# A change to a kernel

A Trainium2 kernel in raw Bass. Each change is traced through the code before it is run; then its result is given, and at the end why.

## The inputs

From the reference program:

~~~python
D_MODEL = 1024
BATCH = 1
SEQ = 512
DEPTH = 1
CHUNK = 128
RET_HEADS = 4
RET_DK = 128
RET_DV = 256
RET_QK_W = RET_HEADS * RET_DK
RET_V_W = RET_HEADS * RET_DV
SGU_GROUPS = 4
SGU_W = 1024
SGU_GW = SGU_W // SGU_GROUPS
D_FF = 2816
CONV_W = 3
ROPE_BASE = 10000.0
EPS = 1e-6
IN_SPLITS = (RET_QK_W, RET_QK_W, RET_V_W, RET_V_W, SGU_W, SGU_W, D_MODEL, D_MODEL)
IN_W = sum(IN_SPLITS)
HEAD_DIM = 64
A_HEADS = 8
A_KV_HEADS = 2
IDX_HEADS = 8
IDX_DIM = 64
TOPK_MAX = 256
B_HEADS = 8
B_KV_HEADS = 2
WINDOW = 128
Q_BLOCK = 128
D_FF_2 = 4 * D_MODEL
ROPE_THETA = 10000.0
RMS_EPS = 1e-6
LN_EPS = 1e-6
A_Q = A_HEADS * HEAD_DIM
A_KV = A_KV_HEADS * HEAD_DIM
IDX_Q = IDX_HEADS * IDX_DIM
B_Q = B_HEADS * HEAD_DIM
B_KV = B_KV_HEADS * HEAD_DIM
SPLIT_SIZES = (A_Q, A_KV, A_KV, IDX_Q, IDX_DIM, IDX_HEADS, B_Q, B_KV, B_KV, D_MODEL, D_MODEL)
D_IN = sum(SPLIT_SIZES)
_drawn_inputs = setup_inputs
def setup_inputs(seed=0):
    out = dict(first_inputs(seed))
    for name, value in second_inputs(seed + 1).items():
        if name != "x":
            out[name + "_2"] = value
    return out
def setup_inputs(seed=0):
    import zlib
    import numpy as np
    out = dict(_drawn_inputs(seed))
    spreads = {}
    factors = {'sgu_ln_b': 3.733,
     'b_spatial': 4.121,
     'conv_b': 3.042,
     'attn_norm_w_2': 8.0,
     'idx_k_norm_w_2': 8.0,
     'idx_k_norm_b_2': 8.0,
     'sinks_2': 41.012,
     'mlp_norm_w_2': 4.093,
     'final_norm_w_2': 8.05}
    for name, (base, spread) in spreads.items():
        noise = np.random.default_rng([zlib.crc32(name.encode()), seed]).standard_normal(out[name].shape)
        drawn = base * np.exp(spread * noise) if base else spread * noise
        out[name] = __import__('jax').numpy.asarray(drawn.astype(out[name].dtype))
    for name, factor in factors.items():
        out[name] = (out[name] * factor).astype(out[name].dtype)
    return out
~~~

## The kernel

This version passes the check below. Parts that the changes do not touch are left out, as marked.

~~~python
import concourse.bass as bass
from concourse import mybir
from contextlib import ExitStack
P = 128
D = 1024
S = 512
NT = S // P
KT = D // P
RET_H, RET_DK, RET_DV = 4, 128, 256
SGU_G = 4
FF = 2816
FB = FF // P
FF2 = 4096
HD = 64
HEADS, KV_HEADS = 8, 2
TOPK = min(256, S // 4)
EPS = 1e-6
NEG = -1.0e30
LOWEST = -3.0e38
STRIP = (2 * NT - 1) * P
IN1_G = 2 * RET_H * RET_DK + RET_H * RET_DV
IN1_U = IN1_G + RET_H * RET_DV
# ... lines 23 to 31 left out
IB_W = IN2_BQ - IN2_IQ2
PAIRS = 2 * NT * HEADS
TILE = [0, 1, 2, 3, 3, 2, 1, 0]
HEAD = [0, 4, 1, 5, 2, 6, 3, 7]
GA_IN = 7
GA_PARTS = 4 * (KT - GA_IN)
PARTS = [2 + 4 * n for n in range(GA_PARTS)] + [23 + n * 11 // 13 for n in range(13)] + [34, 34, 35]
A_T_AT = [2, 3, 4, 5, 6]
def part_of(n):
    if n < GA_PARTS:
        return 0, GA_IN + n // 4, n % 4, 4
    n -= GA_PARTS
    return 1, n // 2, n % 2, 2
def pair(kind, p):
    return [(kind, 2 * p), (kind, 2 * p + 1)] if 0 <= p < PAIRS // 2 else []
def attention_steps():
    steps = []
    for p in range(PAIRS // 2 + 4):
        step = []
# ... lines 51 to 57 left out
        if p > 4 * NT + 4 and p % 4 == 3:
            step.append(("o_split", p // 4 - 1))
        step += [("a_T", n) for n, at in enumerate(A_T_AT) if at == p]
        step += [("part", n) for n, at in enumerate(PARTS) if at == p]
        steps.append(step)
    return steps
def in_order(rank):
    return [e for step in ATTENTION for e in sorted(step, key=rank)]
def later(kind, ranks):
    steps = [[] for _ in range(len(ATTENTION) + 1)]
    for p, step in enumerate(ATTENTION):
        for e in sorted(step, key=lambda e: ranks[p % 2].get(e[0], 4)):
            steps[p + (e[0] == kind)].append(e)
    return [e for p, step in enumerate(steps)
            for e in sorted(step, key=lambda e: 3 if e[0] == kind else ranks[p % 2].get(e[0], 4))]
def has_ticket(kind, n):
    if kind == "part":
        return part_of(n)[2] == part_of(n)[3] - 1
    return kind not in ("values", "sums", "o_split")
ATTENTION = attention_steps()
EVENTS = [e for step in ATTENTION for e in step]
ACT_EVENTS = in_order(lambda e: {"logits": 0, "probs_T": 1, "out_T": 2, "o_split": 4}.get(e[0], 3))
DVE_EVENTS = later("out_T", {0: {"logits": 0, "probs_T": 1, "sums": 2}, 1: {"probs_T": 0, "sums": 1, "logits": 2}})
TICKETED = [e for e in EVENTS if has_ticket(*e)]
RETENTION = [("scores", 0), ("scores", 1), ("values", 0), ("scores", 2), ("values", 1),
             ("scores", 3), ("values", 2), ("values", 3)]
TICKETS = [("h1", 8), ("qkvg", 8), ("conv_cols", 1), ("spatial_T", 1), ("vg", 12), ("qk_T", 8), ("g_end", 4), ("ret", 24), ("sv", 8),
# ... lines 85 to 90 left out
UNITS = [("qkvg", 12), ("sv", 4), ("u", 4), ("a_ret", 4), ("y_ret", 4), ("a_sgu", 4), ("y_sgu", 4),
# ... lines 92 to 94 left out
def starts(parts):
    at, out = 0, {}
    for name, n in parts:
        out[name] = at
        at += n
    return out, at
T0, N_TICKETS = starts(TICKETS)
ROTATING, COLUMN_BANK, VALUES_BANK = 5, 5, 6
PROBS_B, PROBS_A = 8, 8
LATE_COLUMNS = ((1, KT - 2), (1, KT - 1))
def banks():
    out, rotating = [], 0
    for t in range(N_TICKETS):
        n = t - T0["attention"]
        if not 0 <= n < len(TICKETED):
            out.append(t % 8)
        elif TICKETED[n][0] == "part" and part_of(TICKETED[n][1])[:2] not in LATE_COLUMNS:
            out.append(COLUMN_BANK)
        else:
            out.append(rotating % ROTATING)
            rotating += 1
    return out
BANK = banks()
TURN = [BANK[:t].count(BANK[t]) for t in range(N_TICKETS)]
U0, N_UNITS = starts(UNITS)
UNIT = 2048
GIVEN = [0, *range(U0["out1"], N_UNITS)]
JOINT = {phase: U0[phase] + n - 2 for phase, n in (("out1", 4), ("down1", FB // 2), ("out2", 4))}
NEXT = {"out1": "up1", "down1": "kv_iq", "out2": "up2"}
def slot_tables():
    slot, free = {u: u % 2 for u in range(N_UNITS)}, {u: u for u in range(N_UNITS)}
    for phase, u in JOINT.items():
        slot[u], slot[u + 1] = (phase, 0), u % 2
        free[u], free[u + 1] = u - 1, u
        if phase in NEXT:
            slot[u + 2], slot[u + 3] = (u + 1) % 2, (phase, 1)
            free[u + 2], free[u + 3], free[u + 4] = u + 1, u + 1, u + 3
    return slot, free
SLOT, FREE = slot_tables()
def raw_count(u):
    return 32 * (u // 2 + u % 2)
def hi_count(u):
    return sum((v in GIVEN) == (u in GIVEN) for v in range(u + 1))
def event(kind, n):
    return T0["attention"] + TICKETED.index((kind, n))
def column_ticket(which, c):
    return event("part", next(n for n in range(len(PARTS)) if part_of(n)[:2] == (which, c) and has_ticket("part", n)))
B_KV = [T0["b_kv_0"], T0["b_kv_0"] + 1, T0["b_kv_1"], T0["b_kv_1"] + 1]
G_B = [T0["g_b_0"], T0["g_b_1"], T0["g_b_2"]] + [T0["g_b_3"] + n for n in range(5)]
G_A = [T0["g_a"] + c for c in range(GA_IN)] + [column_ticket(0, c) for c in range(GA_IN, KT)]
Y_B = [column_ticket(1, c) for c in range(KT)]
OTB_AT = 40
HI_AT = {1: U0["y_b"], GA_PARTS + 1: U0["y_b"] + 1, GA_PARTS + 9: U0["y_a"]}
def completion_order():
    order = list(range(N_TICKETS))
    for phase, h in (("out1", "h2"), ("down1", "h3"), ("out2", "h4")):
        o, h, k = T0[phase], T0[h], T0["kv_iq"]
        after = [o, o + 1, o + 2, o + 3, o + 4, h, h + 1, o + 5, o + 6, h + 2, h + 3, o + 7]
        if phase == "down1":
            after += [k, h + 4, h + 5, k + 1, h + 6, h + 7, k + 2, k + 3]
        for n, t in enumerate(after):
            order[t] = o + n
    return order
ORDER = completion_order()
FF2_Q = FF2 // 1024
PRODUCTS = ("A11 B11", "A12 B21", "S1 T1", "S2 T2", "S4 B22", "S3 T3", "A22 T4")
LOADS = ("B11", "B21", "B12", "B22")
CHAIN = {0: "a", 1: "b", 2: "c", 3: "a", 4: "c", 5: "a", 6: "a"}
OPENS = (0, 1, 2)
TO_X = ((0, 0), (0, 0), (2, 1), (0, 1), (0, 1), (2, 1), (2, 0))
VECTOR_LOW = 2
def second_mlp():
    up = [[("up", q, j) for j in range(4)] for q in range(FF2_Q)]
    down = [[("down", q, n) for n in range(7)] for q in range(FF2_Q)]
    out = up[0][2:] + up[1]
    for q in range(2, FF2_Q):
        out += down[q - 2] + up[q]
    return out + down[FF2_Q - 2] + down[FF2_Q - 1]
STREAM = second_mlp()
START = [STREAM.index(("down", q, 0)) for q in range(FF2_Q)]
RAW_SLOTS, W_SLOTS, A_SLOTS = 5, 3, 3
def low_count(v):
    by_vector = [kind == "down" and n == VECTOR_LOW for kind, _, n in STREAM]
    return by_vector[v], by_vector[:v + 1].count(by_vector[v])
def raw_places():
    free = [(None, s) for s in range(RAW_SLOTS)]
    place, turn, after, used = {}, {}, {}, [0] * RAW_SLOTS
    for v, (kind, q, j) in enumerate(STREAM):
        names = [j] if kind == "up" else LOADS if j == 0 else ()
        for name in names:
            freed, s = free.pop(0)
            used[s] += 1
            place[kind, q, name], turn[kind, q, name], after[kind, q, name] = s, used[s], freed
        if kind == "up":
            free.append((v, place[kind, q, j]))
        elif j >= 3:
            free.append((v, place[kind, q, {3: "B11", 4: "B22", 5: "B12", 6: "B21"}[j]]))
    return place, turn, after
PLACE, RAW_TURN, RAW_AFTER = raw_places()
HELD = {"B11": "B11", "B21": "B21", "B12": "B12", "B22": "B22", "T1": "B11", "T2": "B11", "T3": "B12", "T4": "B21"}
ADDS = ("T1", "T2", "T3", "T4")
TOKEN_SUMS = ("S3", "S1", "S2", "S4")
def tail_banks():
    out = []
    for kind, q, j in STREAM:
        for k in range(2):
            if kind == "up":
                out.append(2 + (2 * j + k) % 4)
            else:
                out.append({"a": 6 * (q % 2), "b": 2, "c": 4}[CHAIN[j]] + k)
    return out
TAIL_BANK = tail_banks()
class Count:
    def __init__(self, engine, sem):
        self.engine, self.sem, self.n = engine, sem, 0
    def up(self, instruction):
        instruction.then_inc(self.sem, 1)
        self.n += 1
    def wait(self):
        if self.n:
            self.engine.wait_ge(self.sem, self.n)
    def take(self, n=1):
        self.n += n
        self.engine.wait_ge(self.sem, self.n)
def two_blocks(nc: bass.Bass, a, out: bass.AP):
    f32 = mybir.dt.float32
    f32r = mybir.dt.float32r
    ALU = mybir.AluOpType
    ACT = mybir.ActivationFunctionType
    ctx = ExitStack()
    with ctx:
        BASE = (nc.sbuf_base + 31) // 32 * 32
        KB = 1024
        def at(name, shape, offset, dt=f32):
            return nc.alloc_sbuf_tensor_at(name, shape, dt, offset=int(BASE + offset))
# ... lines 230 to 245 left out
        A = small0 + 3776 + 832
# ... lines 247 to 336 left out
        tail_lo3 = at("tail_lo3", [P, UNIT], A + 32 * KB, f32r)
        a_hi = at("a_hi", [P, A_SLOTS, 4, S // 2], A + 64 * KB, f32r)
        a_lo = at("a_lo", [P, A_SLOTS, 4, S // 2], A + 76 * KB, f32r)
        s3 = at("s3", [P, 4, S // 2], 96 * KB)
        spare_at = {"out1": ((80, 88), (64, 72)), "down1": ((0, 8), (16, 24)), "out2": ((16, 24), (48, 56))}
        spare = {(phase, n): [at(f"{part}_{phase}_{n}", [P, UNIT], A + k * KB, f32r)
                              for part, k in zip(("spare_hi", "spare_lo"), pair)]
                 for phase, pairs in spare_at.items() for n, pair in enumerate(pairs)}
        def tail_raw_of(v):
            kind, q, j = STREAM[v]
            name = j if kind == "up" else HELD[PRODUCTS[j].split()[1]]
            return tail_raw[PLACE[kind, q, name]]
        def tail_slot(v):
            s = U0["up2"] % 2
            return [(w_hi[:, s, :], w_lo[:, s, :]), (tail_hi3[:, :], tail_lo3[:, :]),
                    (w_hi[:, 1 - s, :], w_lo[:, 1 - s, :])][v % W_SLOTS]
        def tokens_of(q, name):
            if name == "S3":
                return s3[:, :, :]
            k, t = {"A11": (0, 0), "S2": (0, 0), "A12": (1, 0), "S4": (1, 0), "A21": (0, 1), "S1": (0, 1),
                    "A22": (1, 1)}[name]
            return f2[q % 2][:, 4 * k:4 * k + 4, t * S // 2:(t + 1) * S // 2]
        def probs_of(s):
            return probs_b[:, s % PROBS_B, :] if s < NT * HEADS else probs_a[:, s % PROBS_A, :]
        def slot_of(u):
            s = SLOT[u]
            return (w_hi[:, s, :], w_lo[:, s, :]) if s in (0, 1) else [tile[:, :] for tile in spare[s]]
        ps = ctx.enter_context(nc.psum_tensor("ps", [P, 8, S], f32))
        def sem(name):
            return ctx.enter_context(nc.semaphore(name))
# ... lines 367 to 440 left out
        def bank(t):
            return ps[:, BANK[t], :]
        def await_psum(engine, t, i=0):
            engine.wait_ge(psum_ready, i * 8 + (ORDER[t] + 1))
        def await_evacuated(engine, t, i=0):
            engine.wait_ge(evacuated[BANK[t]], i + (TURN[t] + 1))
        def await_loaded(engine, kind, q, name):
            engine.wait_ge(tail_loaded[PLACE[kind, q, name]], 32 * RAW_TURN[kind, q, name])
        def await_low(engine, v):
            by_vector, n = low_count(v)
            engine.wait_ge(tail_low[by_vector], n)
        block = ctx.enter_context(nc.Block())
        @block.sync
        def _(sp):
            def load(u, src, k, i=0, per=0):
                if u >= 2 or per:
                    sp.wait_ge(unit_split, i * (2 * per) + 2 * (u - 1))
                if len(src.shape) == 4:
                    dst = raw[:, u % 2, :].rearrange("p (k h n) -> p k h n", k=k, h=2)
                    parts = [(dst[:, :, h, :], src[:, :, h, :]) for h in range(2)]
                else:
                    dst = raw[:, u % 2, 0:k * src.shape[2]].rearrange("p (k n) -> p k n", k=k)
                    parts = [(dst[:, h:h + k // 2, :], src[:, h:h + k // 2, :]) for h in (0, k // 2)]
                for h, (part, of) in enumerate(parts):
                    sp.dma_start(part, of).then_inc(raw_loaded[u % 2] if u or per else first_loaded[h], 16)
            def load_heads(u, src):
                sp.wait_ge(unit_split, 2 * (u - 1))
                dst = raw[:, u % 2, :].rearrange("p (k n) -> p k n", k=4)
                for g in range(KV_HEADS):
                    of = src[g * 4 * HD:(g + 1) * 4 * HD, :].rearrange("(k p) n -> p k n", p=HD)
                    sp.dma_start(dst[g * HD:(g + 1) * HD, :, :], of).then_inc(raw_loaded[u % 2], 16)
            def load_x(t):
                sp.dma_start(x[:, t, :], a["x"][0, t * P:(t + 1) * P, :]).then_inc(x_loaded[t], 16)
            load_x(0)
            load_x(1)
            def rows(name):
                return a[name].rearrange("(k p) n -> p k n", p=P)
            def wide(name, c, n=512):
                w = rows(name)
                return [w[:, h * 4:h * 4 + 4, c:c + n] for h in range(2)]
# ... lines 481 to 495 left out
            sp.dma_start(conv_rows[:, 3, :], a["conv_b"].rearrange("(j c) -> j c", c=P)).then_inc(tables_loaded, 16)
            for h, src in enumerate(wide("w_in", 512)):
                load(u + 2 + h, src, 4)
            with sp.Fori(1, 3) as i:
# ... lines 500 to 502 left out
            for b in range(2):
                for h, src in enumerate(wide("w_in", IN1_SV + b * 512)):
                    load(U0["sv"] + 2 * b + h, src, 4)
            def narrow(phase, name, c, n=4):
                for j in range(n):
                    load(U0[phase] + j, rows(name)[:, :, c + j * 256:c + j * 256 + 256], KT)
# ... lines 509 to 513 left out
            def long(phase, name, n, row0=0):
                w = rows(name)
                with sp.Fori(0, n // 2) as i:
                    for j in range(2):
                        load(U0[phase] + j, w[:, bass.ds(i * 4 + (row0 + 2 * j), 2), :], 2, i, 2)
                if n % 2:
                    load(U0[phase] + n - 1, w[:, row0 + 2 * n - 2:row0 + 2 * n, :], 2)
# ... lines 521 to 527 left out
            def load_wide2(phase, c, n=512):
                for h, src in enumerate(wide("w_in2", c, n)):
                    load(U0[phase] + h, src, 4)
            load_wide2("kv_iq", IN2_AK)
# ... lines 532 to 544 left out
            def load_tail(kind, q, name, src):
                freed, slot = RAW_AFTER[kind, q, name], PLACE[kind, q, name]
                if freed is None:
                    if slot < 2:
                        sp.wait_ge(unit_split, 2 * (U0["up2"] + slot + 1))
# ... lines 550 to 553 left out
                else:
                    await_low(sp, freed)
                    was, of, n = STREAM[freed]
                    if was == "down" and n in (3, 4):
                        sp.wait_ge(weights_added, 4 * of + (4 if n == 3 else 3))
                k = src.shape[1]
                dst = tail_raw[slot].rearrange("p (k n) -> p k n", k=k)
                for h in range(2):
                    half = slice(h * k // 2, (h + 1) * k // 2)
                    sp.dma_start(dst[:, half, :], src[:, half, :]).then_inc(tail_loaded[slot], 16)
            for kind, q, j in STREAM:
                if kind == "up":
                    c = q * 1024 + j * 256
# ... lines 567 to 578 left out
        def _(pool):
            def split(u, i=0, n=UNIT):
                s = u % 2
                hi, lo = slot_of(u)
                given = u in GIVEN
                if not given:
                    pool.wait_ge(raw_loaded[s], i * 32 + raw_count(u))
                    if u >= 2:
# ... lines 587 to 594 left out
            def split_all(u, end):
                if u % 2:
                    split(u)
                    u += 1
                with pool.Fori(0, (end - u) // 2) as i:
                    for s in range(2):
                        split(u + s, i)
                if (end - u) % 2:
                    split(end - 1)
# ... lines 604 to 618 left out
            for u in range(U0["out2"], U0["up2"]):
                split(u)
            for v in range(len(STREAM)):
                if low_count(v)[0]:
                    continue
                hi, lo = tail_slot(v)
# ... lines 625 to 630 left out
        def _(pe):
            h_in = Count(pe, h_made)
            def claim(t, i=0):
                if TURN[t]:
                    pe.wait_ge(evacuated[BANK[t]], i + TURN[t])
            def three(dst, a_hi, a_lo, b_hi, b_lo, start, stop, onto=False):
                first = nc.tensor.matmul(dst, a_hi, b_hi, start=start, stop=False, skip_group_check=onto)
                nc.tensor.matmul(dst, a_hi, b_lo, start=False, stop=False, skip_group_check=onto)
                return first, nc.tensor.matmul(dst, a_lo, b_hi, start=False, stop=stop, skip_group_check=onto)
            def weights(u, k, n, i=0, per=0, wait=True):
                if wait:
                    pe.wait_ge(unit_split, i * (2 * per) + 2 * (u + 1))
                pair = slot_of(u + per)
                return [w[:, 0:k * n].rearrange("p (k n) -> p k n", k=k) for w in pair]
# ... lines 645 to 663 left out
            def column(u, t, k, n, c, r_hi, r_lo, i=0, per=0, ready=None):
                hi, lo = weights(u, k, n, i, per, wait=c == 0)
                claim(t, i)
                for kk in range(k):
                    if ready:
                        ready(kk)
                    cc = slice(c * P, (c + 1) * P)
                    first, last = three(bank(t), hi[:, kk, cc], lo[:, kk, cc], r_hi[:, kk, :],
                                        r_lo[:, kk, :], kk == 0, kk == k - 1)
                    if c == 0 and kk == 0:
                        first.then_inc(unit_started, 1)
                last.then_inc(psum_ready, 1)
            def unit_T(u, t, k, n, r_hi, r_lo, i=0, per=0, ready=None):
                for c in range(n // P):
                    column(u, t + c, k, n, c, r_hi, r_lo, i, per, None if c else ready)
            def h1_transposes(tt, half):
                h_in.take()
                transposes(T0["h1"] + 4 * half + tt, [h_rows[:, 4 * half + n, tt * P:(tt + 1) * P] for n in range(4)])
# ... lines 682 to 756 left out
            def long(phase, n, l_hi, l_lo, ready, after=None):
                for j in range(n - 2):
                    unit_L(U0[phase] + j, T0[phase], 2 * j, l_hi, l_lo, j == 0, False, ready)
                if phase in JOINT:
                    last_two_L(U0[phase] + n - 2, T0[phase], 2 * n - 4, l_hi, l_lo, ready, after)
                else:
                    for j in range(n - 2, n):
                        unit_L(U0[phase] + j, T0[phase], 2 * j, l_hi, l_lo, False, j == n - 1, ready)
            def transposes(t, blocks, width=P):
                claim(t)
                for n, src in enumerate(blocks):
                    k = src.shape[0]
                    last = nc.tensor.transpose(ps[:, BANK[t], n * width:n * width + width], src, ident[0:k, 0:k])
                last.then_inc(psum_ready, 1)
            def h_transposes(phase, tt):
                h_in.take()
                for half in range(2):
                    transposes(T0[phase] + 2 * tt + half,
                               [h_rows[:, 4 * half + n, tt * P:(tt + 1) * P] for n in range(4)])
            def warm(t, n):
                for _ in range(n):
                    nc.tensor.matmul(bank(t), idle[:, 0:P], idle[:, P:P + S], start=True, stop=True)
            def await_h(phase, tt):
                for half in range(2):
                    await_evacuated(pe, T0[phase] + 2 * tt + half)
            def narrow(phase, r_hi, r_lo, ready=None):
                for j in range(4):
                    unit_T(U0[phase] + j, T0[phase] + 2 * j, KT, 256, r_hi, r_lo, ready=ready if j == 0 else None)
            def wide(phase, n=512):
                for h in range(2):
                    unit_N(U0[phase] + h, T0[phase], 4, n, 4 * h, h == 0, h == 1)
            def table_transposes():
                pe.wait_ge(tables_loaded, 16 * 9)
                transposes(T0["conv_cols"], [conv_rows[:, n, :] for n in range(4)], 2 * FB)
                transposes(T0["spatial_T"], [spatial[:, g, :] for g in range(SGU_G)])
# ... lines 792 to 872 left out
            def head_pairs(src, tt, t):
                transposes(t, [src[:, tt, r * P:(r + 1) * P] for r in range(4)])
            def await_tickets(base, n):
                for t in range(base, base + n):
                    await_evacuated(pe, t)
            def index_scores(tt):
                n = (tt + 1) * P
                for h in range(HEADS):
                    t = T0[f"index{tt}"] + h
                    claim(t)
                    r = slice(HD * (h % 2), HD * (h % 2) + HD)
                    nc.tensor.matmul(ps[:, BANK[t], 0:n], qT_a[r, h // 2, tt * P:(tt + 1) * P], kT_a[r, 0:n],
                                     start=True, stop=True).then_inc(psum_ready, 1)
            def gb_column(c):
                column(U0["g_b"] + c // 2, G_B[c], KT, 256, c % 2, hT_hi, hT_lo)
# ... lines 888 to 948 left out
            def swa_value(kb, g):
                return bkv[:, kb, P + g * HD:P + (g + 1) * HD]
            def dsa_value(kb, g):
                return kn[:, kb, P + g * HD:P + (g + 1) * HD]
# ... lines 953 to 1011 left out
            def claim_tail(e):
                b = TAIL_BANK[e]
                if b in TAIL_BANK[:e]:
                    pe.wait_ge(tail_taken, max(n for n in range(e) if TAIL_BANK[n] == b) + 1)
                else:
                    pe.wait_ge(evacuated[b], BANK.count(b))
                return ps[:, b, :]
            def up2_unit(v):
                hi, lo = [w.rearrange("p (k n) -> p k n", k=KT) for w in tail_slot(v)]
                await_low(pe, v)
                for c in range(2):
                    dst = claim_tail(2 * v + c)
                    cc = slice(c * P, (c + 1) * P)
                    for kk in range(KT):
                        first, last = three(dst, hi[:, kk, cc], lo[:, kk, cc], hT_hi[:, kk, :], hT_lo[:, kk, :],
                                            kk == 0, kk == KT - 1)
                        if c == 0 and kk == 0:
                            first.then_inc(tail_started, 1)
                    last.then_inc(tail_ready, 1)
            def down2_product(v, q, n):
                hi, lo = [w.rearrange("p (k n) -> p k n", k=4) for w in tail_slot(v)]
                s = (7 * q + n) % A_SLOTS
                await_low(pe, v)
                pe.wait_ge(a_lo_made, 7 * q + n + 1)
                for t in range(2):
                    dst = claim_tail(2 * v + t)
                    tok = slice(t * P, (t + 1) * P)
                    for kk in range(4):
                        first, last = three(dst, a_hi[:, s, kk, tok], a_lo[:, s, kk, tok], hi[:, kk, :], lo[:, kk, :],
                                            n in OPENS and kk == 0, kk == 3, n not in OPENS)
                        if t == 0 and kk == 0:
                            first.then_inc(tail_started, 1)
                    last.then_inc(tail_ready, 1)
            for at_v, (kind, q, j) in enumerate(STREAM):
                if kind == "up":
                    up2_unit(at_v)
                else:
                    down2_product(at_v, q, j)
        FIRST_ACT = [("square", 0), ("square", 1), ("high", 0), ("hT", 0, 0), ("high", 1), ("high", 2), ("square", 2),
                     ("hT", 1, 0), ("square", 3), ("hT", 2, 0), ("hT", 3, 0)] + [("hT", tt, 1) for tt in range(NT)]
        FIRST_DVE = [("rows", 0, 0), ("low", 0), ("hT", 0, 0), ("low", 1), ("rows", 1, 0), ("rows", 2, 0), ("hT", 1, 0),
                     ("rows", 3, 0), ("hT", 2, 0), ("rows", 0, 1), ("hT", 3, 0), ("rows", 1, 1), ("hT", 0, 1),
                     ("rows", 2, 1), ("hT", 1, 1), ("rows", 3, 1), ("hT", 2, 1), ("hT", 3, 1)]
        STEPS = [("A", 0), ("B", 0), ("A", 1), ("C", 0), ("B", 1), ("A", 2), ("C", 1), ("B", 2),
                 ("A", 3), ("C", 2), ("B", 3), ("C", 3)]
        @block.scalar
        def _(act):
# ... lines 1059 to 1063 left out
            def evacuate(t, dst, func, src=None):
                await_psum(act, t)
                nc.scalar.activation(dst, bank(t) if src is None else src, func).then_inc(evacuated[BANK[t]], 1)
            def give_hi(u, i=0, per=0, started=False, n=UNIT):
                s = u % 2
                act.wait_ge(raw_loaded[s], i * (16 * per) + raw_count(u))
                if started:
                    act.wait_ge(unit_started, FREE[u])
                nc.scalar.activation(slot_of(u)[0][:, 0:n], raw[:, s, 0:n], ACT.Copy).then_inc(hi_given, 1)
            def load_gain(n, src):
                act.dma_start(gain[:, n, :], src.partition_broadcast(P)).then_inc(gains_loaded, 16)
            def root_table():
                step.up(nc.scalar.activation(sq[:, 1:2], eps, ACT.Sqrt))
# ... lines 1077 to 1134 left out
            def decay_exp(h):
                act.wait_ge(decay_arg, h + 1)
                nc.scalar.activation(decay[:, h % 2, :], decay[:, h % 2, :], ACT.Exp).then_inc(decay_made, 1)
# ... lines 1138 to 1212 left out
            def up_unit(j, i=0):
                t = T0["up1"] + 2 * j
                if j >= 2 or not isinstance(i, int):
                    act.wait_ge(f_made, i * 4 + (j - 1))
                for c in range(2):
                    await_psum(act, t + c, i)
                    col = i * 4 + (j + c * FB)
                    nc.scalar.activation(taps[:, j % 2, c, :], bank(t + c), ACT.Identity,
                                         bias=conv[:, 3, bass.ds(col, 1)],
                                         scale=conv[:, 1, bass.ds(col, 1)]).then_inc(centre, 1)
                if j or not isinstance(i, int):
                    give_hi(U0["up1"] + j + 2, i, 4)
                await_evacuated(act, t, i)
# ... lines 1226 to 1241 left out
            boundary("norm", T0["down1"], T0["h3"])
            for n, name in enumerate(("ik_norm_w", "ik_norm_b")):
                act.dma_start(ik_gain[:, n, :], a[name].partition_broadcast(P)).then_inc(ik_gain_loaded, 16)
            def evacuate_pairs(t, dst):
                evacuate(t, dst.rearrange("p (r g d) -> p g r d", r=4, g=2), ACT.Copy,
                         bank(t).rearrange("p (g r d) -> p g r d", g=2, r=4))
            def evacuate_T(base, dst):
                for tt in range(NT):
                    evacuate(base + tt, dst[:, :, tt * P:(tt + 1) * P], ACT.Copy,
                             bank(base + tt).rearrange("p (r n) -> p r n", r=4))
            def index_positive(tt):
                n = (tt + 1) * P
                for h in range(HEADS):
                    s = (tt - 1) * HEADS + h
                    t = T0[f"index{tt}"] + h
                    await_psum(act, t)
                    if s >= HEADS:
                        act.wait_ge(hot, 2 * KT + s - HEADS + 1)
                    nc.scalar.activation(relu[:, h, 0:n], ps[:, BANK[t], 0:n],
                                         ACT.Relu).then_inc(evacuated[BANK[t]], 1)
            def evacuate_bkv(tt):
                evacuate(B_KV[tt], bkv[:, tt, :], ACT.Copy, ps[:, BANK[B_KV[tt]], 0:2 * P])
            def gate_b(c):
                evacuate(G_B[c], sig_b[:, c, :], ACT.Sigmoid)
# ... lines 1266 to 1373 left out
            root_table()
            for u in range(JOINT["out2"], U0["up2"] + 2):
                give_hi(u, started=True)
            boundary("plain", T0["out2"], T0["h4"])
            def tail_high(v):
                kind, q, j = STREAM[v]
                if kind == "up":
                    await_loaded(act, kind, q, j)
                else:
                    w = PRODUCTS[j].split()[1]
                    if w[0] == "B":
                        await_loaded(act, kind, q, w)
                    else:
                        act.wait_ge(weights_added, 4 * q + ADDS.index(w) + 1)
                if v < 2:
                    act.wait_ge(unit_started, U0["up2"] + 1)
                else:
                    act.wait_ge(tail_started, v - 1)
                nc.scalar.activation(tail_slot(v)[0], tail_raw_of(v), ACT.Copy).then_inc(tail_hi, 1)
            def token_high(v):
                kind, q, n = STREAM[v]
                a_n = 7 * q + n
                name = PRODUCTS[n].split()[0]
                if name[0] == "A":
                    act.wait_ge(squared, 8 * q + 8)
                else:
                    act.wait_ge(tokens_added, 4 * q + TOKEN_SUMS.index(name) + 1)
                if a_n >= A_SLOTS:
                    before = START[(a_n - A_SLOTS) // 7] + (a_n - A_SLOTS) % 7
                    act.wait_ge(tail_started, before + 2)
                else:
                    act.wait_ge(tail_started, 1)
                nc.scalar.activation(a_hi[:, a_n % A_SLOTS, :, :], tokens_of(q, name), ACT.Copy).then_inc(a_hi_made, 1)
            def square(v, c):
                kind, q, j = STREAM[v]
                if kind == "up":
                    chunk = f2[q % 2][:, 2 * j + c, :]
                    act.wait_ge(tail_taken, 2 * v + c + 1)
                    nc.scalar.activation(chunk, chunk, ACT.Square).then_inc(squared, 1)
            tail_high(0)
            tail_high(1)
            for c in range(4):
                await_evacuated(act, T0["up2"] + c)
                nc.scalar.activation(f2[0][:, c, :], f2[0][:, c, :], ACT.Square).then_inc(squared, 1)
            N = len(STREAM)
            for at_v in range(N):
                if at_v:
                    square(at_v - 1, 1)
                if at_v + 2 < N:
                    tail_high(at_v + 2)
                    if STREAM[at_v + 2][0] == "down":
                        token_high(at_v + 2)
                square(at_v, 0)
            root_table()
            for tt in range(2):
                rms_out.wait()
                act.wait_ge(tail_taken, 2 * (N - 3) + tt + 1)
                step.up(nc.scalar.activation(h_rows[:, :, tt * P:(tt + 1) * P],
                                             x[:, tt, :].rearrange("p (k n) -> p k n", k=KT), ACT.Square,
                                             accum_out=sq[:, 3:4]))
                step.wait()
                rms_out.up(nc.scalar.activation(rms[:, 2 * tt + 1:2 * tt + 2], sq[:, 3:4], ACT.Sqrt,
                                                bias=eps, scale=1.0 / D))
            for half in (1, 0):
                for tt in (2, 3):
                    act.wait_ge(tail_taken, 2 * (N - 1 - half) + tt - 1)
                    nc.scalar.activation(h_rows[:, 4 * half:4 * half + 4, tt * P:(tt + 1) * P],
                                         x[:, tt, half * S:half * S + S].rearrange("p (k n) -> p k n", k=4), ACT.Square,
                                         accum_out=tail_sq[:, 2 * half + tt - 2:2 * half + tt - 1]).then_inc(tail_squares, 1)
                    if half == 0:
                        act.wait_ge(tail_squares, tt + 1)
                        act.wait_ge(tail_bias, 1)
                        rms_out.up(nc.scalar.activation(rms[:, 2 * tt + 1:2 * tt + 2], tail_sq[:, tt - 2:tt - 1], ACT.Sqrt,
                                                        bias=tail_eps[:, tt - 2:tt - 1], scale=1.0 / D))
            act.wait_ge(out_made, NT + 1)
            act.dma_start(out[0, S - P:S, D // 2:D], out_rows[:, NT - 1, D // 2:D]).then_inc(stored, 16)
        @block.vector
        def _(dve):
            step = Count(dve, dve_step)
            rms_in = Count(dve, rms_made)
            h_out = Count(dve, h_made)
# ... lines 1455 to 1457 left out
            V = nc.vector
# ... lines 1459 to 1500 left out
            def low(u, n=UNIT):
                hi, lo = slot_of(u)
                dve.wait_ge(hi_given, hi_count(u))
                for c in (slice(0, n // 2), slice(n // 2, n)):
                    V.tensor_tensor(lo[:, c], raw[:, u % 2, c], hi[:, c].bitcast(f32),
                                    ALU.subtract).then_inc(unit_split, 1)
# ... lines 1507 to 1564 left out
            def rope(src, dst, heads, half, table, tt, tmp, tile_of, count):
# ... lines 1566 to 1574 left out
                last = V.tensor_tensor(tb, t4[:, :, ::-1, :], s, ALU.mult)
                if tile_of is None:
                    step.up(last)
                else:
# ... lines 1579 to 1587 left out
            def decay_args(h):
                if h:
                    dve.wait_ge(decay_arg, h)
                step.up(V.tensor_scalar(decay[:, h % 2, :], distance[:, :], 0.0, lg[:, h:h + 1], ALU.max, ALU.mult))
                step.up(V.tensor_scalar(decay[:, 2, :], distance[:, :], 0.0, gm[0][:, 4 + h:5 + h], ALU.min, ALU.mult))
                step.wait()
                V.tensor_tensor(decay[:, h % 2, :], decay[:, h % 2, :], decay[:, 2, :], ALU.add).then_inc(decay_arg, 1)
# ... lines 1595 to 1663 left out
            def y_low(c):
                hi_in.take()
                lo_out.up(V.tensor_tensor(yT_lo[:, c, :], uT[:, c, :], yT_hi[:, c, :].bitcast(f32), ALU.subtract))
# ... lines 1667 to 1680 left out
            def gate(t, gates, g_ticket, c):
                await_psum(dve, t)
                await_evacuated(dve, g_ticket)
                V.tensor_tensor(gates[:, c, :], bank(t), gates[:, c, :], ALU.mult).then_inc(evacuated[BANK[t]], 1)
            def gate_and_merge(base, gates, other, merged, g_tickets, hi, lo, other_tickets, late=None):
                def low(c):
                    hi_in.take()
                    lo_out.up(V.tensor_tensor(lo[:, c, :], merged[:, c, :], hi[:, c, :].bitcast(f32), ALU.subtract))
# ... lines 1689 to 1698 left out
            def columns(phase):
                return [T0[phase] + c for c in range(KT)]
# ... lines 1701 to 1769 left out
            def index_score(tt):
                n = (tt + 1) * P
                sc = score[tt]
                for h in range(HEADS):
                    await_evacuated(dve, T0[f"index{tt}"] + h)
                    w = ib[:, tt, 256 + HD + h:257 + HD + h]
                    if h == 0:
# ... lines 1777 to 1830 left out
            for kind, s in DVE_EVENTS:
                turn, h = s // HEADS, HEAD[s % HEADS]
                if kind == "logits":
# ... lines 1834 to 1843 left out
                    V.tensor_tensor_reduce(out=probs_of(s)[:, 0:nk * P], in0=ps[:, BANK[t], 0:nk * P], in1=added,
                                           scale=-(HD ** -0.5), scalar=least, op0=ALU.add, op1=ALU.min,
                                           accum_out=nm[:, turn % 2, h:h + 1]).then_inc(evacuated[BANK[t]], 1)
                    if s % HEADS == HEADS - 1 and not branch:
                        await_evacuated(dve, t)
                        V.tensor_tensor(sink_e[:, turn % 2, :], nm[:, turn % 2, :], sink, ALU.add).then_inc(sinks_arg, 1)
# ... lines 1850 to 1895 left out
            boundary("plain", T0["out2"], T0["h4"], None, 0)
            for c in range(4):
                t = T0["up2"] + c
                await_psum(dve, t)
                V.tensor_scalar(f2[0][:, c, :], bank(t), 0.0, None, ALU.max).then_inc(evacuated[BANK[t]], 1)
            def take(v, k):
                kind, q, j = STREAM[v]
                e = 2 * v + k
                if kind == "up":
                    c = 2 * j + k
                    if q >= 2 and c == 0:
                        dve.wait_ge(a_lo_made, 7 * (q - 1))
                    dve.wait_ge(tail_ready, e + 1)
                    V.tensor_scalar(f2[q % 2][:, c, :], ps[:, TAIL_BANK[e], :], 0.0, None,
                                    ALU.max).then_inc(tail_taken, 1)
                else:
                    first, half = TO_X[j]
                    row = x[:, first + k, half * S:half * S + S]
                    dve.wait_ge(tail_taken, e)
                    dve.wait_ge(tail_ready, e + 1)
                    V.tensor_tensor(row, ps[:, TAIL_BANK[e], :], row, ALU.add).then_inc(tail_taken, 1)
            def raw_part(q, name):
                return tail_raw[PLACE["down", q, HELD[name]]]
            def weight_sum(q, name):
                out = raw_part(q, name)
                if name == "T1":
                    await_loaded(dve, "down", q, "B11")
                    await_loaded(dve, "down", q, "B12")
                    await_low(dve, START[q])
                    made = V.tensor_tensor(out, raw_part(q, "B12"), out, ALU.subtract)
                elif name == "T2":
                    await_loaded(dve, "down", q, "B22")
                    await_low(dve, START[q] + 2)
                    made = V.tensor_tensor(out, raw_part(q, "B22"), out, ALU.subtract)
                elif name == "T3":
                    await_loaded(dve, "down", q, "B22")
                    dve.wait_ge(weights_added, 4 * q + 1)
                    made = V.tensor_tensor(out, raw_part(q, "B22"), out, ALU.subtract)
                else:
                    await_low(dve, START[q] + 1)
                    dve.wait_ge(weights_added, 4 * q + 2)
                    made = V.tensor_tensor(out, out, raw_part(q, "T2"), ALU.subtract)
                made.then_inc(weights_added, 1)
            def token_sum(q, name):
                out = tokens_of(q, name)
                if name == "S3":
                    dve.wait_ge(squared, 8 * q + 8)
                    if q:
                        dve.wait_ge(a_lo_made, 7 * (q - 1) + 6)
                    made = V.tensor_tensor(out, tokens_of(q, "A11"), tokens_of(q, "A21"), ALU.subtract)
                elif name == "S1":
                    dve.wait_ge(tokens_added, 4 * q + 1)
                    made = V.tensor_tensor(out, out, tokens_of(q, "A22"), ALU.add)
                elif name == "S2":
                    dve.wait_ge(tokens_added, 4 * q + 2)
                    dve.wait_ge(a_lo_made, 7 * q + 1)
                    made = V.tensor_tensor(out, tokens_of(q, "S1"), out, ALU.subtract)
                else:
                    dve.wait_ge(tokens_added, 4 * q + 3)
                    dve.wait_ge(a_lo_made, 7 * q + 2)
                    made = V.tensor_tensor(out, out, tokens_of(q, "S2"), ALU.subtract)
                made.then_inc(tokens_added, 1)
            def token_low(v):
                kind, q, n = STREAM[v]
                a_n = 7 * q + n
                dve.wait_ge(a_hi_made, a_n + 1)
                V.tensor_tensor(a_lo[:, a_n % A_SLOTS, :, :], tokens_of(q, PRODUCTS[n].split()[0]),
                                a_hi[:, a_n % A_SLOTS, :, :].bitcast(f32), ALU.subtract).then_inc(a_lo_made, 1)
            def weight_low(v):
                hi, lo = tail_slot(v)
                dve.wait_ge(tail_hi, v + 1)
                V.tensor_tensor(lo, tail_raw_of(v), hi.bitcast(f32), ALU.subtract).then_inc(tail_low[1], 1)
            N = len(STREAM)
            for at_v in range(N - 1):
                if at_v:
                    take(at_v - 1, 1)
                kind, q, n = STREAM[at_v]
                coming = next((c for c in range(FF2_Q) if START[c] - at_v in (1, 2)), None)
                if kind == "down" and n == 0:
                    token_sum(q, "S2")
                elif kind == "down" and n == 1:
                    token_sum(q, "S4")
                if kind == "down" and 1 <= n <= 3:
                    weight_sum(q, ADDS[n])
                if coming is not None:
                    token_sum(coming, TOKEN_SUMS[2 - (START[coming] - at_v)])
                if at_v + 2 < N and STREAM[at_v + 2][0] == "down":
                    token_low(at_v + 2)
                if coming is not None and START[coming] - at_v == 1:
                    weight_sum(coming, "T1")
                if kind == "down" and n == 0:
                    weight_low(at_v + 2)
                take(at_v, 0)
            def root(tt):
                rms_in.take()
                r = rstd[:, 2 * tt + 1:2 * tt + 2]
                step.up(V.reciprocal(r, rms[:, 2 * tt + 1:2 * tt + 2]))
                step.wait()
                return r
            def final_gain(tt, half):
                cc = slice(half * S, half * S + S)
                step.up(V.tensor_tensor(out_rows[:, tt, cc], x[:, tt, cc], gain[:, 1, cc], ALU.mult))
            take(N - 2, 1)
            for tt in range(2):
                V.scalar_tensor_tensor(out_rows[:, tt, :], x[:, tt, :], root(tt), gain[:, 1, :],
                                       ALU.mult, ALU.mult).then_inc(out_made, 1)
            dve.wait_ge(tail_taken, 2 * N - 2)
            for tt in (2, 3):
                final_gain(tt, 1)
            dve.wait_ge(tail_squares, 2)
            V.tensor_scalar(tail_eps, tail_sq[:, 2:4], 1.0 / D, EPS, ALU.mult, ALU.add).then_inc(tail_bias, 1)
            for k in range(2):
                take(N - 1, k)
                dve.wait_ge(tail_taken, 2 * N - 1 + k)
                final_gain(2 + k, 0)
            r = root(2)
            V.tensor_scalar(out_rows[:, 2, :], out_rows[:, 2, :], r, None, ALU.mult).then_inc(out_made, 1)
            r = root(3)
            for half in range(2):
                cc = slice(half * S, half * S + S)
                V.tensor_scalar(out_rows[:, 3, cc], out_rows[:, 3, cc], r, None, ALU.mult).then_inc(out_made, 1)
_INS = {"x": "x", "g_pre_mix": "g_pre_mix", "w_in": "w_in", "ret_decay_logit": "ret_decay_logit",
# ... lines 2018 to 2025 left out
_LAYERED = {"attn_norm", "w_in2", "ik_norm_w", "ik_norm_b", "w_branch_a", "w_branch_b", "w_out2",
            "mlp_norm", "w_up2", "w_down2"}
def _tables(np):
    def rope(half):
        inv = (1.0 / (10000.0 ** (np.arange(half, dtype=np.float64) / half))).astype(np.float32)
        ang = np.arange(S, dtype=np.float32)[:, None] * inv[None, :]
        c, s = np.cos(ang.astype(np.float64)), np.sin(ang.astype(np.float64))
        t = np.stack([c, -s, s], axis=1).astype(np.float32)
        return np.ascontiguousarray(t.reshape(NT, P, 3, half).transpose(1, 0, 2, 3))
    q, k = np.arange(P)[:, None], np.arange(P)[None, :]
    band = np.concatenate([np.where(k > q, 0.0, NEG), np.where(k <= q, 0.0, NEG)], axis=1)
    distance = np.arange(STRIP)[None, :] - (NT - 1) * P - np.arange(P)[:, None]
    return {"rope1": rope(RET_DK // 2), "rope2": rope(HD // 2), "band": band.astype(np.float32),
            "distance": distance.astype(np.float32), "ident": np.eye(P, dtype=np.float32)}
def kernel(**inputs):
# ... lines 2041 to 2046 left out
    def declare(name, array):
        arrays[f"in_{name}"] = array
        a[name] = nc.dram_tensor(f"in_{name}", array.shape, _mybir.dt.from_np(array.dtype),
                                 kind="ExternalInput").ap()
# ... lines 2051 to 2056 left out
    out = nc.dram_tensor("out", (1, S, D), _mybir.dt.float32, kind="ExternalOutput").ap()
# ... lines 2058 to 2061 left out
~~~

## The check

Each version is built for the chip and then run in the instruction-level simulator with its race detector on. The run must end, and the outputs must be finite and agree with the reference within bounds. A version can fail by a data race, a semaphore race, a deadlock, NaN or inf, wrong values, a read of memory that it has not written, or a refusal by the build. The simulator fills memory that was never written with NaN and refuses most reads of bytes that still belong to an earlier tile.

## Change 1, to the kernel above

~~~diff
--- before.py
+++ after.py
@@ -162,19 +162,21 @@
 CHAIN = {0: "a", 1: "b", 2: "c", 3: "a", 4: "c", 5: "a", 6: "a"}
 OPENS = (0, 1, 2)
 TO_X = ((0, 0), (0, 0), (2, 1), (0, 1), (0, 1), (2, 1), (2, 0))
-VECTOR_LOW = 2
+VECTOR_LOW = (2, 3, 5, 6)
+BETWEEN = (("up", 0), ("down", 0), ("down", 1), ("up", 1), ("down", 2), ("down", 3), ("up", 2), ("down", 4), ("up", 3),
+           ("down", 5), ("down", 6))
 def second_mlp():
     up = [[("up", q, j) for j in range(4)] for q in range(FF2_Q)]
     down = [[("down", q, n) for n in range(7)] for q in range(FF2_Q)]
-    out = up[0][2:] + up[1]
-    for q in range(2, FF2_Q):
-        out += down[q - 2] + up[q]
-    return out + down[FF2_Q - 2] + down[FF2_Q - 1]
+    out = up[0][2:] + up[1] + down[0]
+    for q in range(1, FF2_Q - 1):
+        out += [up[q + 1][n] if kind == "up" else down[q][n] for kind, n in BETWEEN]
+    return out + down[FF2_Q - 1]
 STREAM = second_mlp()
-START = [STREAM.index(("down", q, 0)) for q in range(FF2_Q)]
+AT = {step: v for v, step in enumerate(STREAM)}
 RAW_SLOTS, W_SLOTS, A_SLOTS = 5, 3, 3
 def low_count(v):
-    by_vector = [kind == "down" and n == VECTOR_LOW for kind, _, n in STREAM]
+    by_vector = [kind == "down" and n in VECTOR_LOW for kind, _, n in STREAM]
     return by_vector[v], by_vector[:v + 1].count(by_vector[v])
 def raw_places():
     free = [(None, s) for s in range(RAW_SLOTS)]
@@ -1399,7 +1401,7 @@
                 else:
                     act.wait_ge(tokens_added, 4 * q + TOKEN_SUMS.index(name) + 1)
                 if a_n >= A_SLOTS:
-                    before = START[(a_n - A_SLOTS) // 7] + (a_n - A_SLOTS) % 7
+                    before = AT["down", (a_n - A_SLOTS) // 7, (a_n - A_SLOTS) % 7]
                     act.wait_ge(tail_started, before + 2)
                 else:
                     act.wait_ge(tail_started, 1)
@@ -1921,18 +1923,18 @@
                 if name == "T1":
                     await_loaded(dve, "down", q, "B11")
                     await_loaded(dve, "down", q, "B12")
-                    await_low(dve, START[q])
+                    await_low(dve, AT["down", q, 0])
                     made = V.tensor_tensor(out, raw_part(q, "B12"), out, ALU.subtract)
                 elif name == "T2":
                     await_loaded(dve, "down", q, "B22")
-                    await_low(dve, START[q] + 2)
+                    await_low(dve, AT["down", q, 2])
                     made = V.tensor_tensor(out, raw_part(q, "B22"), out, ALU.subtract)
                 elif name == "T3":
                     await_loaded(dve, "down", q, "B22")
                     dve.wait_ge(weights_added, 4 * q + 1)
                     made = V.tensor_tensor(out, raw_part(q, "B22"), out, ALU.subtract)
                 else:
-                    await_low(dve, START[q] + 1)
+                    await_low(dve, AT["down", q, 1])
                     dve.wait_ge(weights_added, 4 * q + 2)
                     made = V.tensor_tensor(out, out, raw_part(q, "T2"), ALU.subtract)
                 made.then_inc(weights_added, 1)
@@ -1970,21 +1972,19 @@
                 if at_v:
                     take(at_v - 1, 1)
                 kind, q, n = STREAM[at_v]
-                coming = next((c for c in range(FF2_Q) if START[c] - at_v in (1, 2)), None)
-                if kind == "down" and n == 0:
-                    token_sum(q, "S2")
-                elif kind == "down" and n == 1:
-                    token_sum(q, "S4")
+                coming = next((c for c in range(FF2_Q) if AT["down", c, 0] - at_v in (1, 2)), None)
+                if kind == "down" and n < 2:
+                    token_sum(q, TOKEN_SUMS[2 + n])
+                if coming is not None:
+                    token_sum(coming, TOKEN_SUMS[2 - (AT["down", coming, 0] - at_v)])
+                if at_v + 2 < N and STREAM[at_v + 2][0] == "down":
+                    token_low(at_v + 2)
+                    if low_count(at_v + 2)[0]:
+                        weight_low(at_v + 2)
+                if coming is not None and AT["down", coming, 0] - at_v == 1:
+                    weight_sum(coming, "T1")
                 if kind == "down" and 1 <= n <= 3:
                     weight_sum(q, ADDS[n])
-                if coming is not None:
-                    token_sum(coming, TOKEN_SUMS[2 - (START[coming] - at_v)])
-                if at_v + 2 < N and STREAM[at_v + 2][0] == "down":
-                    token_low(at_v + 2)
-                if coming is not None and START[coming] - at_v == 1:
-                    weight_sum(coming, "T1")
-                if kind == "down" and n == 0:
-                    weight_low(at_v + 2)
                 take(at_v, 0)
             def root(tt):
                 rms_in.take()
~~~

### Trace

1. Hunks in order.
 - Constants: `VECTOR_LOW = (2, 3, 5, 6)` moves the low halves of four products per quarter to the vector queue (`tail_low[1]`). `BETWEEN` interleaves up q+1 with down q. `second_mlp` now emits down[0] whole after up[1]. `AT` replaces `START`. `low_count` tests membership.
 - ACT `token_high`: `before` comes from `AT`, for the `a_hi` slot wait on `tail_started`.
 - DVE `weight_sum`: the `await_low` indices come from `AT`, touching `tail_low` and the raw weight slots.
 - DVE loop: `coming` uses `AT`. S2/S4 use `TOKEN_SUMS[2 + n]`. `token_low` and `weight_low` for `at_v + 2` now precede `weight_sum(q, ADDS[n])`, and the fixed `weight_low` at n == 0 is gone.

2. The stream with `FF2_Q` = 4 has v0-1 = up0 j2,3, v2-5 = up1, and v6-12 = down0 n0..6. Then v13 up2_0, v14 d1_0, v15 d1_1, v16 up2_1, v17 d1_2, v18 d1_3, v19 up2_2, v20 d1_4, v21 up2_3, v22 d1_5, v23 d1_6. v24-34 repeat this for up3/down2, and v35-41 = down3. N = 42, and every step appears once. AT of n=0 is 6, 14, 25, 35.

3. Does `raw_places` run out of its 5 slots? v0-5 pop and append one each, which leaves 5 free. v6 pops 4, leaving 1. v9, v10, v11 and v12 append, giving 5 again. v13 is neutral and v14 leaves 1. v16 pops 1 and appends 1. v18 appends, giving 2, v19 is neutral, v20 gives 3, v21 is neutral, and v22 and v23 give 5. The pop never meets an empty list, so the module builds here. Part of `load_tail` is left out; its printed branch waits for `await_low` and `weights_added`.

4. Do the interleaved ups overwrite an open PSUM chain? Chain c (banks 4,5) opens at product 2 and continues at product 4. For q=1 these are v17 and v20. The only up between them is v19 (j=2), whose banks are 2+(4 % 4) = 2 and 3. v16 (j=1, banks 4,5) precedes product 2 and v21 (j=3, banks 4,5) follows product 4. Chain b (banks 2,3) is used by product 1 at v15 alone, and v19 claims those banks through `tail_taken`. Chain a for q=1 uses banks 6,7, which no up uses; for q=2 it uses 0,1. No chain is broken.

5. Do ups overwrite live tokens in `f2`? up2 writes `f2[0]` from v13; `take` waits `a_lo_made` >= 7*(2-1) = 7, all seven of down0. up3 writes `f2[1]` from v24 with wait 14, all of down1. Both counts are produced at `at_v` 10 and 21, earlier in the DVE order, so these waits are safe and satisfiable in themselves.

6. Token sums: S3 of q=1 is at `at_v` 12 and waits `a_lo_made` >= 6, whose sixth increment is `token_low(11)` at `at_v` 9. S3 of q=3 is at 33 and waits `squared` >= 32; the last of those is ACT's `square(32, 1)` at its step 33, fed by `take(32, 1)`, which opens DVE's step 33. S1 follows one step later. The `tokens_added` order per quarter remains S3, S1, S2, S4.

7. The first trips around down0 need care, since the position of `weight_sum` changed. The DVE steps are:
 - `at_v` 4 (coming, distance 2): S3, then `token_low(6)`. ACT's `tail_high(6)` needs only B11 loaded, then `token_high(6)` needs `squared` >= 8.
 - `at_v` 5 (distance 1): S1, `token_low(7)`, then T1. ACT's `tail_high(7)` needs B21 loaded. T1 waits `await_low(dve, 6)`, a pool low. It then raises `weights_added` to 1.
 - `at_v` 6 (down0 n=0): S2, `token_low(8)`, `weight_low(8)`. Product 2 is "S1 T1". ACT's `tail_high(8)` waits `weights_added` >= 4*0 + 0 + 1 = 1, already provided.

8. Next, `at_v` 7 (down0 n=1). Step 9 of the stream is down0 n=3, product "S2 T2". The new DVE order is `take(6, 1)`, `token_sum(0, "S4")`, `token_low(9)`, `weight_low(9)`, and only afterwards `weight_sum(0, ADDS[1])`, that is T2. Does `token_low(9)` depend on T2? It does `dve.wait_ge(a_hi_made, a_n + 1)` with a_n = 3, so it needs 4. The fourth increment is from ACT's `token_high(9)`.

9. The ACT queue at its `at_v` 7 runs `square(6, 1)` (nothing for a down), then `tail_high(at_v + 2)`, then `token_high(at_v + 2)`. `tail_high(9)` has w = "T2" and takes the branch `act.wait_ge(weights_added, 4 * q + ADDS.index(w) + 1)` = 2. `weights_added` stands at 1 after T1. Its only increment is `made.then_inc(weights_added, 1)` in `weight_sum`, and the second one is T2, placed behind `token_low(9)` on the DVE queue. The Trainium skill's page "TensorE: Matmul & The Clock Gate" says the scalar and vector queues are strict FIFO, so neither can pass its blocked head. ACT waits for T2, and DVE waits for an `a_hi` that ACT issues after that wait.

10. Could some other source raise either semaphore? `a_hi_made` is printed only in `token_high`, and `token_high(9)` is the fourth call (v6, v7, v8, v9). The DVE wait for 4 cannot be met by the three earlier ones. Even with `token_low(9)` removed from consideration, `weight_low(9)` waits `tail_hi` >= 10, which is `tail_high(9)` itself, so the cycle closes a second way. Nothing left out lies between these lines in the DVE loop or the ACT loop. The old order placed `weight_sum(q, ADDS[n])` ahead of `token_low`, so T2 came first.

11. Is the cycle also present for q=1? There T2 is at `at_v` 15 and product 3 is v18, prepared at `at_v` 16, so T2 precedes it. T2's own wait, `await_low(dve, 17)`, is served by `weight_low(17)` just before it at `at_v` 15, which is the reason for the move. T3 at 17 and T4 at 18 precede the preparation of v22 and v23 at 20 and 21. q=2 has the same spacing. down3 is consecutive like down0: T2 at 36 sits behind `token_low(38)`, the same cycle again. down0 meets it first.

12. Are T3 and T4 in down0 affected likewise? T3 (n=2, `at_v` 8) feeds v11, prepared at 9; T4 (`at_v` 9) feeds v12, prepared at 10. Both would be in time. Only T2 has a distance of exactly two.

13. `AT["down", (a_n - A_SLOTS) // 7, ...]` for a_n = 3 gives AT of d0_0 = 6, wait `tail_started` >= 8. PE starts v7 from lows already made at step 5, so this wait is satisfiable and harmless.

14. Weighing: banks, raw slots, token buffers and the checked counts hold. The new order of `weight_sum` after `token_low` in a consecutive down quarter makes a circular wait between ACT (`weights_added` >= 2) and DVE (`a_hi_made` >= 4) at `at_v` 7, on every schedule. No access checked here runs unordered before that point. The forecast is a deadlock in down0.

Verdict before the run: it deadlocks (chance of passing: 2 in 100).

### Result

The version deadlocked.

~~~text
DeadlockException: Deadlock detected!
simulate(): machine quiescent with 19 timeline(s) still parked — deadlock:
  core 0 I-12032: parked on SemWait { wait: SyncWait { sync_type: semaphore, id: 188, ant_name: Some("a_hi_made"), wait_mode: sem_ge_imm, wait_value: Some(4), wait_reg: None }, receive_overhead_ns: 7 }
  core 0 I-569: parked on SemWait { wait: SyncWait { sync_type: semaphore, id: 181, ant_name: Some("tail_low_dve"), wait_mode: sem_ge_imm, wait_value: Some(2), wait_reg: None }, receive_overhead_ns: 0 }
  core 0 I-7313: parked on SemWait { wait: SyncWait { sync_type: semaphore, id: 181, ant_name: Some("tail_low_dve"), wait_mode: sem_ge_imm, wait_value: Some(2), wait_reg: None }, receive_overhead_ns: 12 }
  core 0 I-779: parked on SemWait { wait: SyncWait { sync_type: semaphore, id: 179, ant_name: Some("tail_hi"), wait_mode: sem_ge_imm, wait_value: Some(11), wait_reg: None }, receive_overhead_ns: 35 }
[cut]
~~~

## Trying a fix

Steps 8 to 11 found it: `a_hi_made` 4 is `token_low(9)`. `tail_low_dve` 2 is `await_low` of step 9; `tail_hi` 11 is likely Pool's low of step 10. ACT's wait is cut off. T2 must precede preparation of product 3, yet follow product 2's low.

~~~diff
--- before.py
+++ after.py
@@ -1978,4 +1978,8 @@
                 if coming is not None:
                     token_sum(coming, TOKEN_SUMS[2 - (AT["down", coming, 0] - at_v)])
+                own_sum = kind == "down" and 1 <= n <= 3
+                early = own_sum and AT["down", q, 2] < at_v + 2
+                if early:
+                    weight_sum(q, ADDS[n])
                 if at_v + 2 < N and STREAM[at_v + 2][0] == "down":
                     token_low(at_v + 2)
@@ -1984,5 +1988,5 @@
                 if coming is not None and AT["down", coming, 0] - at_v == 1:
                     weight_sum(coming, "T1")
-                if kind == "down" and 1 <= n <= 3:
+                if own_sum and not early:
                     weight_sum(q, ADDS[n])
                 take(at_v, 0)
~~~

In down0 and down3, T2 now precedes `token_low` at 7 and 36, with product 2's low already made at 6 and 35. In down1 and down2, T2 stays late at 15 and 26, behind `weight_low(17)` and `weight_low(28)`. T3 and T4 run early everywhere, needing only earlier sums, loads and Pool lows. Raw-slot releases and `tail_started` waits close on recount. The remaining risk is an ordering resting on left-out Pool or load lines. Chance of passing: 88 in 100.

The patched version passed the check.

The pass confirms that T2 ahead of `token_low` ends the cycle in down0 and down3; the patched version was not run on a chip. Pool as the waiter for `tail_hi` 11 was a guess at left-out lines. The patch cures the fault and keeps the new stream and vector lows. It gives up the change's order for T4 in each quarter and for T3 in down0 and down3, which the cycle did not require.

## Why change 1 failed

An in-order queue must not hold a producer behind a wait that can end only after that producer has run. The rule comes from the code's waits plus the skill pages' strict FIFO for ScalarE and VectorE. The earlier kernel was protected because `weight_sum(q, ADDS[n])` stood before `token_low`. A chip would hang too, since the same in-order queues wait on each other.

The trace in hindsight. The forecast was right, and by the right cause. Steps 8 to 10 decided it, and their counts hold on recount.

Step 7 is false in "`tail_high(6)` needs only B11 loaded": it also waits `tail_started` >= 5. Step 13 is false in "from lows already made at step 5": DVE step 5 makes only v7's token low, while the weight low of v7 is Pool's, as 1 is not in `VECTOR_LOW`. Step 1 is false in that `VECTOR_LOW` "moves the low halves of four products": product 2 was already the vector queue's, so three move and four are there in all. None of these alters the finding.

Step 3 rested partly on `load_tail`, whose lines are partly left out. The failing run stopped in down0 and did not reach the same cycle in down3 (step 11). The patched version ran through both quarters with T2 early.

To carry over. When a software-pipelined loop is reordered, check for each producer that its own queue meets no wait ahead of it that depends on its result (here the preparation two steps ahead, in the same iteration), and trace both in-order queues through the back-to-back stretches as well as the interleaved ones.
